# A change to a kernel

A Trainium2 kernel in raw Bass. Each change is traced through the code before it is run; then its result is given, and at the end why.

## The inputs

From the reference program:

~~~python
D_MODEL = 1024
BATCH = 1
SEQ = 512
DEPTH = 2
MEM_LEN = 256
N_EVEN = (DEPTH + 1) // 2
N_ODD = DEPTH // 2
MIX_WIDTH = D_MODEL
EPS = 1e-6
Q_BLOCK = 128
HGRN_DIM = 128
HGRN_WIDTH = MIX_WIDTH // 2
HGRN_HEADS = HGRN_WIDTH // HGRN_DIM
HGRN_CHUNK = 64
DIFF_WIDTH = MIX_WIDTH - HGRN_WIDTH
DIFF_HEADS = 4
DIFF_V_DIM = DIFF_WIDTH // DIFF_HEADS
DIFF_QK_DIM = DIFF_V_DIM // 2
FOX_WIDTH = MIX_WIDTH // 2
FOX_HEADS = 8
FOX_DIM = FOX_WIDTH // FOX_HEADS
CONV_CH = MIX_WIDTH - FOX_WIDTH
CONV_WIDTH = 31
XATTN_HEADS = 4
XATTN_DIM = D_MODEL // XATTN_HEADS
D_FF = 2816
EVEN_IN = 4 * HGRN_WIDTH + 3 * DIFF_WIDTH
EVEN_SPLITS = [HGRN_WIDTH, 2 * HGRN_WIDTH, 3 * HGRN_WIDTH, 4 * HGRN_WIDTH,
               4 * HGRN_WIDTH + DIFF_WIDTH, 4 * HGRN_WIDTH + 2 * DIFF_WIDTH]
ODD_IN = 3 * FOX_WIDTH + FOX_HEADS + 2 * CONV_CH
ODD_SPLITS = [FOX_WIDTH, 2 * FOX_WIDTH, 3 * FOX_WIDTH, 3 * FOX_WIDTH + FOX_HEADS,
              3 * FOX_WIDTH + FOX_HEADS + CONV_CH]
~~~

The reference program's inputs, by name, type and shape:

~~~text
x: float32 [1, 512, 1024]
mem: float32 [1, 256, 1024]
ffn_norm_pre: float32 [2, 2, 1024]
ffn_norm_post: float32 [2, 2, 1024]
ffn_w_gate: float32 [2, 2, 1024, 2816]
ffn_w_up: float32 [2, 2, 1024, 2816]
ffn_w_down: float32 [2, 2, 2816, 1024]
mix_norm_pre: float32 [2, 1024]
mix_norm_post: float32 [2, 1024]
even_w_in: float32 [1, 1024, 3584]
even_w_out: float32 [1, 1024, 1024]
hgrn_lb_logits: float32 [1, 512]
hgrn_norm_g: float32 [1, 512]
diff_lambda: float32 [1, 4, 64]
diff_norm_g: float32 [1, 512]
odd_w_in: float32 [1, 1024, 2568]
odd_w_out: float32 [1, 1024, 1024]
fox_f_bias: float32 [1, 8]
conv_w: float32 [1, 31, 512]
conv_b: float32 [1, 512]
conv_ln_g: float32 [1, 512]
conv_ln_b: float32 [1, 512]
xattn_norm_pre: float32 [2, 1024]
xattn_norm_post: float32 [2, 1024]
mem_norm_g: float32 [2, 1024]
xattn_w_q: float32 [2, 1024, 1024]
xattn_w_kv: float32 [2, 1024, 2048]
xattn_w_o: float32 [2, 1024, 1024]
~~~

## The kernel

This version passes the check below. Parts that the changes do not touch are left out, as marked.

~~~python
import math
from collections import Counter
import numpy as np
import concourse.bass as bass
from concourse import mybir
D = 1024
SEQ = 512
MEM = 256
FF = 2816
DEPTH = 2
assert (DEPTH + 1) // 2 == 1
P = 128
KT = D // P
TT = SEQ // P
MT = MEM // P
EPS = 1e-6
GC = 512
PK = 2
RAW_SLOTS = 4
SPLIT_SLOTS = 4
LOOKAHEAD = 3
HEAD = 128
FOX_HEADS = 8
CONV_W = 31
CONV_T = 4
FF_PASSES = ((0, 6), (6, 5))
NEG = -1e30
FFN_PRE, FFN_POST, MIX_PRE, MIX_POST, X_PRE, X_POST = 0, 32, 64, 80, 96, 112
MEM_G, HGRN_G, DIFF_G, CONV_B, LN_G, LN_B, CONV_TAPS = 128, 144, 148, 152, 156, 160, 164
N_VEC = CONV_TAPS + CONV_W * CONV_T
def stages():
    out = []
    def ffn(l, j):
        for n, (g0, ng) in enumerate(FF_PASSES):
            out.append(("gate_up", l, (j, n), ng, KT // PK))
            out.append(("down", l, (j, n), 2, ng))
    for l in range(DEPTH):
        ffn(l, 0)
        out.append(("even_in", l, None, 7, 4) if l % 2 == 0 else ("odd_in", l, None, 6, 4))
        out.append(("mix_out", l, None, 2, 4))
        out.append(("kv", l, None, 4, 4))
        out.append(("xq", l, None, 2, 4))
        out.append(("xo", l, None, 2, 4))
        ffn(l, 1)
    return out
EVEN_COLS = [("a_f", 512), ("a_q", 0), ("a_g", 1536), ("a_i", 1024), ("b_q", 2048), ("b_k", 2560), ("b_v", 3072)]
ODD_COLS = [("d_a", 1544), ("d_g", 2056), ("c_f", 1536), ("c_q", 0), ("c_k", 512), ("c_v", 1024)]
TOKEN_MAJOR = ("a_i", "b_v", "c_v")
DIFF_STEPS = [(h, b) for h in range(4) for b in range(TT)]
FOX_STEPS = [(h, b) for h in range(4) for b in range(TT)]
X_STEPS = [(h, b) for h in range(2) for b in range(TT)]
LEVELS = [64, 32, 16, 8, 4, 2, 1]
CROSS = [(1, 0), (2, 1), (3, 2), (2, 0), (3, 1), (3, 0)]
def build(nc, A, out):
    f32, f32r, bf16, i8 = mybir.dt.float32, mybir.dt.float32r, mybir.dt.bfloat16, mybir.dt.int8
    ALU, ACT, AX = mybir.AluOpType, mybir.ActivationFunctionType, mybir.AxisListType
    MUL, ADD, SUB = ALU.mult, ALU.add, ALU.subtract
    LAM_INIT = 0.8 - 0.6 * math.exp(-0.3 * 0)
    FLOAT = 4
    top = [(int(nc.sbuf_base) + 511) // 512 * 512]
    def place(name, shape, dt=f32, at=None, size=FLOAT):
        n = (int(np.prod(shape[1:])) * size + 31) // 32 * 32
        if at is None:
            at = top[0]
            top[0] += n
        assert at + n <= nc.sbuf_usable_end, (name, at + n - nc.sbuf_usable_end)
        return nc.alloc_sbuf_tensor_at(name, shape, dt, offset=at)
    NB = 4 * SEQ
    h = place("h", [P, KT, SEQ])
    y_at = top[0]
    y = place("y", [P, KT, SEQ])
    x_at = top[0]
    xhi = place("xhi", [P, KT, SEQ], f32r)
    xlo = place("xlo", [P, KT, SEQ], f32r)
    raw = place("raw", [P, RAW_SLOTS, PK, GC])
    whi = place("whi", [P, SPLIT_SLOTS, PK, GC], f32r)
    wlo = place("wlo", [P, SPLIT_SLOTS, PK, GC], f32r)
    memT = place("memT", [P, KT, MEM])
    ring = place("ring", [P, 4, SEQ])
    rsb = place("rsb", [P, SEQ])
    diag = place("diag", [P, TT, P])
    ident = place("ident", [P, P])
    ones = place("ones", [P, P])
    vec = place("vec", [P, N_VEC])
    neg_half = place("neg_half", [P, 16])
    var = place("var", [P, 16])
    rstd = place("rstd", [P, 16])
    rstd_in = place("rstd_in", [P, TT])
# ... lines 89 to 97 left out
    level_mask = place("level_mask", [P, len(LEVELS) + 1, P], i8, size=1)
# ... lines 99 to 109 left out
    mid_hi = place("mid_hi", [P, 12, SEQ], f32r, at(0))
    mid_lo = place("mid_lo", [P, 12, SEQ], f32r, at(6144))
# ... lines 112 to 114 left out
    a_k = place("a_k", [P, 4, SEQ], f32, at(NB))
    a_q = place("a_q", [P, 4, SEQ], f32, at(2 * NB))
    a_g = place("a_g", [P, 4, SEQ], f32, at(3 * NB))
    a_v = place("a_v", [P, TT, SEQ], f32, at(4 * NB))
    b_q = place("b_q", [P, 4, SEQ], f32, at(5 * NB))
    b_k = place("b_k", [P, 4, SEQ], f32, at(6 * NB))
    b_v = place("b_v", [P, TT, SEQ], f32, at(7 * NB))
    alibi = place("alibi", [4, SEQ], f32r, at(8 * NB))
    soft = place("soft", [P, 4, SEQ], f32, y_at)
    logf = place("logf", [P, 4, SEQ], f32, y_at + NB * FLOAT)
    cross = place("cross", [P, 24, P], f32, y_at)
    lv = place("lv", [P, 2, 4 * SEQ], f32, x_at)
    scoresT = place("scoresT", [P, 16, P], f32, x_at + 2 * NB * FLOAT)
    kd2 = place("kd2", [P, 4, 2, P], f32, x_at + 3 * NB * FLOAT)
    kd3 = place("kd3", [P, 4, P], f32, x_at + (3 * NB + 1024) * FLOAT)
    probs = place("probs", [P, 2, 2, SEQ], f32, x_at)
    probsT = place("probsT", [P, 2 * TT, P], f32, x_at + NB * FLOAT)
    U0 = CONV_W - 1
    UN = CONV_T * (U0 + SEQ)
# ... lines 134 to 147 left out
    PS = nc.alloc_psum_tensor("ps", [P, 8, 512], f32)
    flat = lambda t: t.rearrange("p a b -> p (a b)")
    blocks_of = lambda b0, b1: PS[:, b0:b1, :].rearrange("p a (b j) -> p (a b) j", j=P)
    def sem(name):
        return nc.alloc_semaphore(name)
# ... lines 153 to 155 left out
    hi_made, lo_made, pieces_used = map(sem, ("hi_made", "lo_made", "pieces_used"))
# ... lines 157 to 163 left out
    h_squared, h_summed, ring_squared, ring_summed = map(sem, (
        "h_squared", "h_summed", "ring_squared", "ring_summed"))
    var_ready, rstd_ready, diag_ready, spread_ready, spread_used = map(sem, (
        "var_ready", "rstd_ready", "diag_ready", "spread_ready", "spread_used"))
    gate_scaled, up_scaled, gate_silu, product_ready, mid_hi_ready, mid_lo_ready = map(sem, (
        "gate_scaled", "up_scaled", "gate_silu", "product_ready", "mid_hi_ready", "mid_lo_ready"))
    y_ready, proj_ready, v_ready, y_mixed = map(sem, ("y_ready", "proj_ready", "v_ready", "y_mixed"))
    scores_ready, negmax_ready, exp_done, probs_ready = map(sem, (
        "scores_ready", "negmax_ready", "exp_done", "probs_ready"))
    probsT_ready, probsT_copied, o_ready, o_copied = map(sem, (
        "probsT_ready", "probsT_copied", "o_ready", "o_copied"))
    softplus_ready, level_diff, level_exp, level_ready, level_scores, level_merged = map(sem, (
        "softplus_ready", "level_diff", "level_exp", "level_ready", "level_scores", "level_merged"))
    decay_ready, cross_ready, cross_scores, cross_copied, cum_ready, cum_hi_ready, cum_lo_ready = map(sem, (
        "decay_ready", "cross_ready", "cross_scores", "cross_copied", "cum_ready", "cum_hi_ready", "cum_lo_ready"))
    sigmoid_ready, conv_ready, conv_summed, conv_centred, conv_scaled = map(sem, (
        "sigmoid_ready", "conv_ready", "conv_summed", "conv_centred", "conv_scaled"))
    y_silu = sem("y_silu")
    STAGES = stages()
    total_pieces = sum(ng * n for _, _, _, ng, n in STAGES) - 3 * (DEPTH // 2)
    def group_pieces(kind, g, n):
        return 1 if kind == "odd_in" and ODD_COLS[g][0] == "c_f" else n
    def straight_groups(ng):
        return 2 if ng % 2 == 0 else 1
    def column_name(kind, g):
        return {"even_in": EVEN_COLS, "odd_in": ODD_COLS}[kind][g][0] if kind in ("even_in", "odd_in") else ""
    def from_h(kind, arg):
        return kind in ("even_in", "odd_in", "xq") or (kind == "gate_up" and arg[1] == 0)
    def gain_of(kind, l, arg):
        return {"even_in": MIX_PRE, "odd_in": MIX_PRE, "xq": X_PRE}[kind] + l * KT if kind != "gate_up" else \
            FFN_PRE + (2 * l + arg[0]) * KT
    def ends_sublayer(kind, arg):
        return kind in ("mix_out", "xo") or (kind == "down" and arg[1] == 1)
    def post_gain(kind, l, arg):
        return {"mix_out": MIX_POST, "xo": X_POST}[kind] + l * KT if kind != "down" else \
            FFN_POST + (2 * l + arg[0]) * KT
    def diff_block(i):
        return i // TT, i % TT
    class Engine:
        def __init__(self, eng, chain):
            self.eng, self.chain = eng, chain
            self.made, self.seen, self.last = Counter(), Counter(), None
            self.piece = self.group = 0
        def run(self, ins, s=None, n=1):
            s = self.chain if s is None else s
            self.made[s.name] += n
            ins.then_inc(s, n)
            self.last = (s, self.made[s.name])
        def own(self):
            self.eng.wait_ge(*self.last)
        def await_(self, s, n=1):
            self.seen[s.name] += n
            self.eng.wait_ge(s, self.seen[s.name])
        def release_banks(self):
            self.eng.wait_ge(*self.last).then_inc(bank_free[self.group % 2], 1)
        def group_done(self):
            self.eng.wait_ge(pieces_used, self.piece + SPLIT_SLOTS)
# ... lines 221 to 244 left out
        def load(base, g, halves):
            slot = base % RAW_SLOTS
            sp.wait_ge(lo_made, base + 1 + 4 * g)
            for dst, src in halves(slot):
                sp.dma_start(dst, src).then_inc(raw_full[slot], 16)
        def two_rows(w, k0, c0):
            def halves(slot):
                for i in range(2):
                    yield raw[:, slot, i, :], w[(k0 + i) * P:(k0 + i + 1) * P, c0:c0 + GC]
            return halves
        def gate_and_up(l, j, kp, c0):
            def halves(slot):
                for i, name in enumerate(("ffn_w_gate", "ffn_w_up")):
                    w = A[name][l, j].rearrange("(k p) n -> p k n", p=P)
                    yield raw[:, slot, :, i * 256:(i + 1) * 256], w[:, 2 * kp:2 * kp + 2, bass.ds(c0, 256)]
            return halves
        def forget_rows(w, c0):
            def halves(slot):
                dst = raw[:, slot].rearrange("p a (b n) -> p (a b) n", n=P)
                src = w.rearrange("(k p) n -> p k n", p=P)
                for i in range(2):
                    yield dst[:, 4 * i:4 * i + 4, :], src[:, 4 * i:4 * i + 4, c0:c0 + P]
            return halves
        piece = 0
        for kind, l, arg, ng, np_ in STAGES:
# ... lines 270 to 306 left out
    def _(pool):
        E = Engine(pool, pool_step)
        g = nc.gpsimd
        def on_diagonal(t, pattern):
            E.run(g.memset(t, 0.0))
            E.own()
            E.run(g.affine_select(out=t, in_=t, compare_op=ALU.not_equal, fill=1.0, base=0,
                                  pattern=pattern, channel_multiplier=1))
# ... lines 315 to 330 left out
        E.run(g.affine_select(out=causal_neg[:], in_=causal_neg[:], compare_op=ALU.is_ge, fill=NEG, base=0,
                              pattern=[[-1, P]], channel_multiplier=1))
# ... lines 333 to 346 left out
        def power(n):
            E.await_(var_ready)
            E.run(g.tensor_tensor(rstd[:, 0:n], var[:, 0:n], neg_half[:, 0:n], ALU.pow), rstd_ready)
        power(MT)
        products = 0
        for kind, l, arg, ng, np_ in STAGES:
# ... lines 353 to 355 left out
                def multiply(n):
                    pool.wait_ge(gate_silu, n)
                    pool.wait_ge(up_scaled, n)
                    g.tensor_tensor(up[:], gate[:], up[:], MUL).then_inc(product_ready, 1)
# ... lines 360 to 374 left out
    def _(act):
        E = Engine(act, scalar_step)
        a = nc.scalar.activation
        def split(base, g=0):
            slot = base % RAW_SLOTS
            act.wait_ge(raw_full[slot], 32 * (base // RAW_SLOTS + 1) + 32 * g)
            act.wait_ge(pieces_used, base + 1 + 4 * g)
            a(flat(whi[:, slot]), flat(raw[:, slot]), ACT.Copy).then_inc(hi_made, 1)
        def split_next():
            if E.piece + LOOKAHEAD < total_pieces:
                split(E.piece + LOOKAHEAD)
            E.piece += 1
        def open_input(gain):
            for k in range(KT):
                E.await_(h_ready)
                E.run(a(xhi[:, k, :], h[:, k, :], ACT.Copy, scale=vec[:, gain + k:gain + k + 1]), xhi_ready)
            split(E.piece + LOOKAHEAD)
            for k in range(KT):
                E.run(a(y[:, k, :], h[:, k, :], ACT.Square), h_squared)
        def square_into_ring(src):
            n = E.made[ring_squared.name]
            if n >= 4:
                act.wait_ge(ring_summed, n - 3)
            E.run(a(ring[:, n % 4, :], src, ACT.Square), ring_squared)
        def input_from_y(ready=None):
            for k in range(KT):
                if ready is not None:
                    E.await_(ready)
                E.run(a(xhi[:, k, :], y[:, k, :], ACT.Copy), xhi_ready)
        def memory_input(l):
            for k in range(KT):
                E.run(a(m_hi[:, k, :], memT[:, k, :], ACT.Copy,
                        scale=vec[:, MEM_G + l * KT + k:MEM_G + l * KT + k + 1]), m_hi_ready)
# ... lines 408 to 440 left out
        for kind, l, arg, ng, np_ in STAGES:
# ... lines 442 to 452 left out
            if kind == "gate_up":
                def body(base, g, n, tile, skip_split=False):
                    for kp in range(4):
                        if not (skip_split and kp == 0):
                            split(base + kp + LOOKAHEAD, g)
                    act.wait_ge(gate_scaled, n)
                    a(gate[:], gate[:], ACT.Silu).then_inc(gate_silu, 1)
                    act.wait_ge(product_ready, n)
                    a(mid_hi[:, tile, :], up[:], ACT.Copy).then_inc(mid_hi_ready, 1)
                first = straight_groups(ng)
                for q in range(first):
# ... lines 464 to 468 left out
                mids += ng
                E.made[mid_hi_ready.name] = mids
                E.last = (mid_hi_ready, mids)
                E.piece += 4 * ng
                E.group += ng
                continue
            for g in range(ng):
                for kp in range(group_pieces(kind, g, np_)):
                    if early and g == 0 and kp == 0:
                        E.piece += 1
                    else:
                        split_next()
                bank = 4 * (E.group % 2)
                name = column_name(kind, g)
                if kind in ("mix_out", "xo", "down"):
                    if ends_sublayer(kind, arg):
                        for c in range(4):
                            E.await_(y_ready)
                            square_into_ring(y[:, 4 * g + c, :])
                    else:
# ... lines 489 to 499 left out
                else:
                    E.await_(proj_ready)
                    if name == "a_f":
                        E.run(a(a_k[:], a_b[:], ACT.Sigmoid, scale=-1.0))
# ... lines 504 to 516 left out
                        E.own()
                        E.run(a(c_z[:, 1, :], c_z[:, 1, :], ACT.Ln, bias=ones[0:FOX_HEADS, 0:1]), softplus_ready)
                        E.await_(cum_ready)
                        E.run(a(cum_hi[:], c_z[:, 0, :], ACT.Copy), cum_hi_ready)
                E.group += 1
            if kind == "even_in":
                for n in range(len(LEVELS)):
                    E.await_(level_diff)
                    E.run(a(lv[:, n % 2, :], lv[:, n % 2, :], ACT.Exp), level_exp)
                act.wait_ge(level_scores, len(LEVELS))
                E.run(a(lv[:, 0, :], flat(a_b[:]), ACT.Exp), decay_ready)
                E.run(a(tile_decay[:], a_b[:].rearrange("p h (t j) -> p h t j", j=P)[:, :, :, P - 1], ACT.Exp),
                      decay_ready)
                E.await_(level_diff)
                E.run(a(lv[:, 1, :], lv[:, 1, :], ACT.Exp), decay_ready)
                E.await_(cross_scores)
# ... lines 533 to 560 left out
    def _(dve):
        E = Engine(dve, vector_step)
        v = nc.vector
        def split(base, g=0):
            slot = base % RAW_SLOTS
            dve.wait_ge(hi_made, base + 1 + 4 * g)
            v.tensor_tensor(flat(wlo[:, slot]), flat(raw[:, slot]), flat(whi[:, slot]).bitcast(f32),
                            SUB).then_inc(lo_made, 1)
        def split_next():
            if E.piece + LOOKAHEAD < total_pieces:
                split(E.piece + LOOKAHEAD)
            E.piece += 1
        def make_diag(cols):
            E.run(v.tensor_tensor(diag[:], ident[:].unsqueeze(1).broadcast_to([P, TT, P]),
                                  cols.unsqueeze(2).broadcast_to([P, TT, P]), MUL), diag_ready)
        def variance(src, n, cols):
            E.run(v.tensor_scalar(var[:, 0:cols], src, 1.0 / n, EPS, MUL, ADD), var_ready)
        def input_stats(bank):
            E.await_(h_summed)
            variance(PS[:, bank, 0:TT], D, TT)
            E.await_(rstd_ready)
            E.run(v.tensor_copy(rstd_in[:], rstd[:, 0:TT]))
            make_diag(rstd[:, 0:TT])
        def input_spread(bank):
            E.await_(spread_ready)
            E.run(v.tensor_copy(rsb[:], PS[:, bank + 1, :]), spread_used)
            E.own()
        def input_lo(k, gain=None):
            E.await_(xhi_ready)
            if gain is None:
                E.run(v.tensor_tensor(xlo[:, k, :], y[:, k, :], xhi[:, k, :].bitcast(f32), SUB), xlo_ready)
            else:
                E.run(v.scalar_tensor_tensor(out=xlo[:, k, :], in0=h[:, k, :], scalar=vec[:, gain + k:gain + k + 1],
                                             in1=xhi[:, k, :].bitcast(f32), op0=MUL, op1=SUB), xlo_ready)
        def memory_lo(l):
            for k in range(KT):
                E.await_(m_hi_ready)
                c = MEM_G + l * KT + k
                E.run(v.scalar_tensor_tensor(out=m_lo[:, k, :], in0=memT[:, k, :], scalar=vec[:, c:c + 1],
                                             in1=m_hi[:, k, :].bitcast(f32), op0=MUL, op1=SUB), m_lo_ready)
# ... lines 601 to 617 left out
        def attention(n_steps, nk_of, scale, differential, meanwhile=None):
# ... lines 619 to 646 left out
        E.run(v.tensor_reduce(out=lam[:, 0:2], in_=lam_in[:, 0:4:2, :], axis=AX.X, op=ADD), lam_exp)
# ... lines 648 to 685 left out
        def convolve(n):
            for _ in range(n):
                next(conv_left, None)
# ... lines 689 to 693 left out
        for n_stage, (kind, l, arg, ng, np_) in enumerate(STAGES):
# ... lines 695 to 697 left out
            if kind == "gate_up":
                def body(base, g, n, tile, with_stats=False, bank=0):
# ... lines 700 to 707 left out
                    if started:
                        dve.wait_ge(product_ready, n - 1)
                    v.tensor_tensor(gate[:], PS[:, bank:bank + 2, :],
                                    rsb[:].unsqueeze(1).broadcast_to([P, 2, SEQ]), MUL).then_inc(gate_scaled, 1)
                    if started:
                        dve.wait_ge(mid_lo_ready, n - 1)
                    v.tensor_tensor(up[:], PS[:, bank + 2:bank + 4, :],
                                    rsb[:].unsqueeze(1).broadcast_to([P, 2, SEQ]), MUL).then_inc(up_scaled, 1)
                    dve.wait_ge(up_scaled, n).then_inc(bank_free[bank // 4], 1)
                    dve.wait_ge(mid_hi_ready, n)
                    v.tensor_tensor(mid_lo[:, tile, :], up[:], mid_hi[:, tile, :].bitcast(f32),
                                    SUB).then_inc(mid_lo_ready, 1)
# ... lines 720 to 731 left out
                continue
            if kind == "mix_out":
                memory_lo(l)
            first_bank = 4 * (E.group % 2)
            if kind == "odd_in":
                E.run(v.memset(u[:, :, 0:U0], 0.0))
            for g in range(ng):
                bank = 4 * (E.group % 2)
                name = column_name(kind, g)
                for kp in range(group_pieces(kind, g, np_)):
                    split_next()
                    if stats and g == 0 and kp == 0:
                        input_stats(other)
                    if kind == "odd_in" and g >= 3:
                        convolve(5)
                if stats and g == 0:
                    input_spread(other)
                if kind in ("down", "mix_out", "xo"):
                    E.group_done()
                    for c in range(4):
                        k = 4 * g + c
                        if kind == "down" and arg[1] == 1:
                            E.run(v.tensor_tensor(y[:, k, :], PS[:, bank + c, :], y[:, k, :], ADD), y_ready)
                        else:
                            E.run(v.tensor_copy(y[:, k, :], PS[:, bank + c, :]), y_ready)
                    E.release_banks()
                elif name in TOKEN_MAJOR or (kind == "kv" and g >= 2):
                    pass
# ... lines 760 to 795 left out
                    if name == "d_g":
                        E.await_(sigmoid_ready)
                        E.run(v.tensor_tensor(u[:, :, U0:], u[:, :, U0:], sg[:], MUL))
                        E.own()
                E.group += 1
            if kind == "even_in":
                E.group_done()
                E.run(v.memset(scoresT[:], 0.0))
                bflat = flat(a_b[:])
                def halves(t, L):
                    t = t.rearrange("p (b r j) -> p b r j", r=2, j=L)
                    return t[:, :, 0, :], t[:, :, 1, :]
                def level_sub(n):
                    L = LEVELS[n]
                    nb = 4 * SEQ // (2 * L)
                    left, right = halves(bflat, L)
                    ref = left[:, :, L - 1:L].broadcast_to([P, nb, L])
                    if n >= 2:
                        dve.wait_ge(level_scores, n - 1)
                    dl, dr = halves(lv[:, n % 2, :], L)
                    E.run(v.tensor_tensor(dl, ref, left, SUB))
                    E.run(v.tensor_tensor(dr, right, ref, SUB), level_diff)
                def level_mul(n):
                    L = LEVELS[n]
                    E.await_(level_exp)
                    dl, dr = halves(lv[:, n % 2, :], L)
                    kl, _ = halves(flat(a_k[:]), L)
                    _, qr = halves(flat(a_q[:]), L)
                    E.run(v.tensor_tensor(dl, dl, kl, MUL))
                    E.run(v.tensor_tensor(dr, dr, qr, MUL), level_ready)
                def level_merge(n):
                    E.await_(level_scores)
                    if n:
                        dve.wait_ge(level_merged, n)
                    E.run(v.copy_predicated(scoresT[:], level_mask[:, n, :].unsqueeze(1).broadcast_to([P, 16, P]),
                                            blocks_of(4 * (n % 2), 4 * (n % 2) + 4)), level_merged)
                n_levels = len(LEVELS)
                level_sub(0)
                for n in range(n_levels):
                    if n + 1 < n_levels:
                        level_sub(n + 1)
                    level_mul(n)
                    if n >= 1:
                        level_merge(n - 1)
                level_merge(n_levels - 1)
                level_merge(n_levels)
                b4 = a_b[:].rearrange("p h (t j) -> p (h t) j", j=P)
                E.run(v.tensor_tensor(lv[:, 1, :].rearrange("p (t j) -> p t j", j=P),
                                      b4[:, :, P - 1:P].broadcast_to([P, 16, P]), b4, SUB), level_diff)
                E.await_(decay_ready, 3)
                E.run(v.tensor_tensor(lv[:, 0, :], lv[:, 0, :], flat(a_q[:]), MUL))
                E.run(v.tensor_tensor(lv[:, 1, :], lv[:, 1, :], flat(a_k[:]), MUL))
                E.own()
# ... lines 849 to 906 left out
    def _(pe):
        E = Engine(pe, None)
        mm = nc.tensor.matmul
        def three(out_ap, lh, ll, rh, rl, start, stop):
            mm(out_ap, lh, rl, start=start, stop=False)
            mm(out_ap, ll, rh, start=False, stop=False)
            return mm(out_ap, lh, rh, start=False, stop=stop)
        def spread(bank):
            E.await_(diag_ready)
            for t in range(TT):
                last = mm(PS[:, bank, t * P:(t + 1) * P], ones[:], diag[:, t, :], start=True, stop=True)
            E.run(last, spread_ready)
        def column_sums(bank, c0, tile, start, stop):
            for t in range(TT):
                last = mm(PS[:, bank, c0 + t:c0 + t + 1], tile[:, t * P:(t + 1) * P], ones[:, 0:1],
                          start=start and t == 0, stop=stop and t == TT - 1, skip_group_check=True)
            return last
        unread = [False, False]
        def wait_banks(group):
            if group >= 2:
                pe.wait_ge(bank_free[group % 2], group // 2)
            if unread[group % 2]:
                E.await_(spread_used)
                unread[group % 2] = False
        def attention(n_steps, qk, blocks, pv):
            e0, c0, o0 = E.seen[exp_done.name], E.seen[probsT_copied.name], E.seen[o_copied.name]
            def scores(i):
                if i >= 2:
                    pe.wait_ge(exp_done, e0 + 2 * (i - 1))
                E.run(qk(i), scores_ready)
            scores(0)
            scores(1)
            for i in range(n_steps):
                bl = blocks(i)
                E.await_(probs_ready, len({m for m, _ in bl}))
                if i >= 1:
                    pe.wait_ge(probsT_copied, c0 + i)
                for n, (m, kt) in enumerate(bl):
                    last = nc.tensor.transpose(blocks_of(4, 6)[:, n, :], probs[:, i % 2, m, kt * P:(kt + 1) * P],
                                               ident[:])
                E.run(last, probsT_ready)
                if i + 2 < n_steps:
                    scores(i + 2)
                pe.wait_ge(probsT_copied, c0 + i + 1)
                if i >= 2:
                    pe.wait_ge(o_copied, o0 + i - 1)
                E.run(pv(i, PS[:, 6 + i % 2, :]), o_ready)
            E.seen[exp_done.name] = e0 + 2 * n_steps
            E.seen[probsT_copied.name] = c0 + n_steps
            E.seen[o_copied.name] = o0 + n_steps
            pe.wait_ge(exp_done, e0 + 2 * n_steps)
            pe.wait_ge(o_copied, o0 + n_steps)
        def weights(base, g=0):
            pe.wait_ge(lo_made, base + 1 + RAW_SLOTS + 4 * g)
        def feature_major(slot, kp, n_kp, bank, src_hi, src_lo, k_of, n=SEQ):
            for i in range(PK):
                k = k_of(kp, i)
                for c in range(4):
                    cols = slice(c * P, (c + 1) * P)
                    last = three(PS[:, bank + c, 0:n], whi[:, slot, i, cols], wlo[:, slot, i, cols],
                                 src_hi[:, k, :], src_lo[:, k, :], kp + i == 0, kp == n_kp - 1 and i == PK - 1)
            return last
        def token_major(slot, kp, n_kp, bank, src_hi, src_lo, tiles):
            for i in range(PK):
                k = 2 * kp + i
                for t in range(tiles):
                    toks = slice(t * P, (t + 1) * P)
                    last = three(PS[:, bank + t, :], src_hi[:, k, toks], src_lo[:, k, toks],
                                 whi[:, slot, i, :], wlo[:, slot, i, :], kp + i == 0,
                                 kp == n_kp - 1 and i == PK - 1)
            return last
        def forget_gates(slot, bank):
            w = [t[:, slot].rearrange("p a (b n) -> p (a b) n", n=P) for t in (whi, wlo)]
            for k in range(KT):
                last = three(PS[:, bank, :], w[0][:, k, :], w[1][:, k, :], xhi[:, k, :], xlo[:, k, :],
                             k == 0, k == KT - 1)
            return last
        T = nc.tensor.transpose
        pe.wait_ge(x_loaded, 16)
        pe.wait_ge(consts_ready, 1)
        for k in range(KT):
            for t in range(TT):
                last = T(PS[:, k, t * P:(t + 1) * P], x_in[:, t, k * P:(k + 1) * P], ident[:])
            E.run(last, transposed)
        pe.wait_ge(rows_loaded, 16 * 13)
        pe.wait_ge(h_ready, 1)
        n1 = CONV_TAPS - MEM_G
        n2 = CONV_W * CONV_T
        T(PS[:, 0, 0:P], rows[:, 0, :], ident[:])
        T(PS[:, 0, P:P + n1], rows[0:n1, 1, :], ident[0:n1, 0:n1])
        E.run(T(PS[:, 0, CONV_TAPS:CONV_TAPS + n2], rows[0:n2, 2, :], ident[0:n2, 0:n2]), transposed)
        pe.wait_ge(h_ready, KT)
        E.await_(mem_scaled, MT)
        memo = PS[:, 4:8, :].rearrange("p a (b j) -> p (a b) j", j=MEM)
# ... lines 1001 to 1007 left out
        for kind, l, arg, ng, np_ in STAGES:
# ... lines 1009 to 1014 left out
            if kind == "gate_up":
                def body(base, g, group, n, with_stats=False):
                    bank = 4 * (group % 2)
                    for kp in range(4):
                        weights(base + kp, g)
                        if kp == 0:
                            pe.wait_ge(bank_free[group % 2], group // 2 + n)
                        pe.wait_ge(xlo_ready, x_ready + 2 * kp + 2)
                        slot = (base + kp) % SPLIT_SLOTS
                        feature_major(slot, kp, 4, bank, xhi, xlo, lambda a_, b_: 2 * a_ + b_).then_inc(pieces_used, 1)
                        if with_stats and kp == 2:
                            input_sums(group)
# ... lines 1027 to 1029 left out
                def input_sums(group):
                    wait_banks(group + 1)
                    for k in range(KT):
                        E.await_(h_squared)
                        last = column_sums(4 * ((group + 1) % 2), 0, y[:, k, :], k == 0, k == KT - 1)
                    E.run(last, h_summed)
# ... lines 1036 to 1041 left out
                        body(E.piece + 4 * (first + q), 2 * i, E.group + first + q, i)
                E.piece += 4 * ng
                E.group += ng
                continue
            if kind == "down":
                m0, mids = mids, mids + np_
            for g in range(ng):
                wait_banks(E.group)
                bank = 4 * (E.group % 2)
                other = 4 * ((E.group + 1) % 2)
                name = column_name(kind, g)
                n_kp = group_pieces(kind, g, np_)
                for kp in range(n_kp):
                    weights(E.piece)
                    slot = E.piece % SPLIT_SLOTS
                    if kind == "down":
                        pe.wait_ge(mid_lo_ready, m0 + kp + 1)
                        last = feature_major(slot, kp, n_kp, bank, mid_hi, mid_lo, lambda a_, b_: 2 * a_ + b_)
                    elif kind == "kv":
                        pe.wait_ge(m_lo_ready, E.seen[m_lo_ready.name])
                        last = feature_major(slot, kp, 4, bank, m_hi, m_lo, lambda a_, b_: 2 * a_ + b_, MEM) \
                            if g < 2 else token_major(slot, kp, 4, bank, m_hi, m_lo, MT)
                    else:
                        pe.wait_ge(xlo_ready, x_ready + (KT if name == "c_f" else 2 * kp + 2))
                        last = forget_gates(slot, bank) if name == "c_f" else \
                            token_major(slot, kp, 4, bank, xhi, xlo, TT) if name in TOKEN_MAJOR else \
                            feature_major(slot, kp, 4, bank, xhi, xlo, lambda a_, b_: 2 * a_ + b_)
                    last.then_inc(pieces_used, 1)
                    E.piece += 1
                    if stats and g == 0 and kp == 2:
                        wait_banks(E.group + 1)
# ... lines 1073 to 1086 left out
                for c in range(4):
                    E.await_(ring_squared)
                    E.run(column_sums(other, 0, ring[:, E.made[ring_summed.name] % 4, :], False, c == 3), ring_summed)
                spread(bank + 1)
                unread[bank // 4] = True
            if kind == "even_in":
                for q in range(2):
                    wait_banks(E.group + q)
                for n in range(len(LEVELS) + 1):
                    if n < len(LEVELS):
                        E.await_(level_ready)
                    if n >= 2:
                        pe.wait_ge(level_merged, n - 1)
                    for b in range(16):
                        tok = slice(b * P, (b + 1) * P)
                        lhs, rhs = (lv[:, n % 2, tok],) * 2 if n < len(LEVELS) else \
                            (flat(a_k[:])[:, tok], flat(a_q[:])[:, tok])
                        last = mm(blocks_of(4 * (n % 2), 4 * (n % 2) + 4)[:, b, :], lhs, rhs, start=True, stop=True)
                    E.run(last, level_scores)
                pe.wait_ge(level_merged, len(LEVELS) + 1)
                E.await_(cross_ready)
                kd = lv[:, 1, :].rearrange("p (h t j) -> p h t j", t=TT, j=P)
                for hd in range(4):
                    for n, (i, j) in enumerate(CROSS):
                        key = kd[:, hd, j, :] if i - j == 1 else kd2[:, hd, j, :] if i - j == 2 else kd3[:, hd, :]
                        last = mm(blocks_of(0, 6)[:, 6 * hd + n, :], key,
# ... lines 1113 to 1124 left out
                def qk(i):
                    hd, qb = i // TT, i % TT
                    nk = (qb + 1) * P
                    for m in range(2):
                        o = PS[:, 2 * (i % 2) + m, :]
                        r = slice(64 * m, 64 * m + 64)
                        mm(o[:, 0:nk], b_q[r, hd, qb * P:nk], b_k[r, hd, 0:nk], start=True, stop=False)
                        mm(o[:, 0:nk], head_sel[0:4, hd, :], alibi[:, 0:nk], start=False, stop=False)
                        last = mm(o[:, qb * P:nk], ident_bf[:], causal_neg[:], start=False, stop=True)
                    return last
                def pv(i, o):
                    hd, qb = i // TT, i % TT
                    for kt in range(qb + 1):
                        last = mm(o[:, 0:P], b_v[:, kt, hd * P:(hd + 1) * P], probsT[:, kt, :],
                                  start=kt == 0, stop=kt == qb)
                    return last
# ... lines 1141 to 1152 left out
                def qk(i):
                    pair, qb = i // TT, i % TT
                    nk = (qb + 1) * P
                    for m in range(2):
                        o = PS[:, 2 * (i % 2) + m, :]
                        r = slice(64 * m, 64 * m + 64)
                        sel = head_sel[:, 2 * pair + m, :]
                        mm(o[:, 0:nk], c_q[r, pair, qb * P:nk], c_k[r, pair, 0:nk], start=True, stop=False)
                        mm(o[:, 0:nk], sel, cum_lo[:, 0:nk], start=False, stop=False)
                        mm(o[:, 0:nk], sel, cum_hi[:, 0:nk], start=False, stop=False)
                        last = mm(o[:, qb * P:nk], ident_bf[:], causal_neg[:], start=False, stop=True)
                    return last
                def pv(i, o):
                    pair, qb = i // TT, i % TT
                    for m in range(2):
                        c = (2 * pair + m) * 64
                        for kt in range(qb + 1):
                            last = mm(o[64 * m:64 * m + 64, 0:P], c_v[:, kt, c:c + 64],
                                      probsT[:, m * (qb + 1) + kt, :], start=kt == 0, stop=kt == qb)
                    return last
# ... lines 1173 to 1186 left out
                def qk(i):
                    pair, qb = i // TT, i % TT
                    for m in range(2):
                        for kt in range(2):
                            ft = 2 * (2 * pair + m) + kt
                            last = mm(PS[:, 2 * (i % 2) + m, 0:MEM], x_q[:, ft, qb * P:(qb + 1) * P], x_k[:, ft, :],
                                      start=kt == 0, stop=kt == 1)
                    return last
                def pv(i, o):
                    pair = i // TT
                    for m in range(2):
                        for half in range(2):
                            n = 2 * m + half
                            c = (4 * pair + n) * P
                            for kt in range(MT):
                                last = mm(o[:, n * P:(n + 1) * P], x_v[:, kt, c:c + P], probsT[:, 2 * m + kt, :],
                                          start=kt == 0, stop=kt == MT - 1)
                    return last
# ... lines 1205 to 1212 left out
INPUTS = ["x", "mem", "ffn_norm_pre", "ffn_norm_post", "ffn_w_gate", "ffn_w_up", "ffn_w_down",
# ... lines 1214 to 1216 left out
def kernel(**inputs):
# ... lines 1218 to 1221 left out
    for name in INPUTS:
        a = np.ascontiguousarray(inputs[name])
        arrays[name + "_dram"] = a
        tensors[name] = nc.dram_tensor(name + "_dram", a.shape, mybir.dt.from_np(a.dtype), kind="ExternalInput").ap()
    out = nc.dram_tensor("out_dram", (1, SEQ, D), mybir.dt.float32, kind="ExternalOutput").ap()
# ... lines 1227 to 1230 left out
~~~

## The check

Each version is built for the chip and then run in the instruction-level simulator with its race detector on. The run must end, and the outputs must be finite and agree with the reference within bounds. A version can fail by a data race, a semaphore race, a deadlock, NaN or inf, wrong values, a read of memory that it has not written, or a refusal by the build. The simulator fills memory that was never written with NaN and refuses most reads of bytes that still belong to an earlier tile.

## Change 1, to the kernel above

~~~diff
--- before.py
+++ after.py
@@ -76,6 +76,7 @@
     whi = place("whi", [P, SPLIT_SLOTS, PK, GC], f32r)
     wlo = place("wlo", [P, SPLIT_SLOTS, PK, GC], f32r)
     memT = place("memT", [P, KT, MEM])
+    ring_at = top[0]
     ring = place("ring", [P, 4, SEQ])
     rsb = place("rsb", [P, SEQ])
     diag = place("diag", [P, TT, P])
@@ -123,8 +124,8 @@
     soft = place("soft", [P, 4, SEQ], f32, y_at)
     logf = place("logf", [P, 4, SEQ], f32, y_at + NB * FLOAT)
     cross = place("cross", [P, 24, P], f32, y_at)
-    lv = place("lv", [P, 2, 4 * SEQ], f32, x_at)
-    scoresT = place("scoresT", [P, 16, P], f32, x_at + 2 * NB * FLOAT)
+    lv = place("lv", [P, 2, 4 * SEQ], f32, y_at)
+    scoresT = place("scoresT", [P, 16, P], f32, ring_at)
     kd2 = place("kd2", [P, 4, 2, P], f32, x_at + 3 * NB * FLOAT)
     kd3 = place("kd3", [P, 4, P], f32, x_at + (3 * NB + 1024) * FLOAT)
     probs = place("probs", [P, 2, 2, SEQ], f32, x_at)
@@ -167,7 +168,7 @@
         "var_ready", "rstd_ready", "diag_ready", "spread_ready", "spread_used"))
     gate_scaled, up_scaled, gate_silu, product_ready, mid_hi_ready, mid_lo_ready = map(sem, (
         "gate_scaled", "up_scaled", "gate_silu", "product_ready", "mid_hi_ready", "mid_lo_ready"))
-    y_ready, proj_ready, v_ready, y_mixed = map(sem, ("y_ready", "proj_ready", "v_ready", "y_mixed"))
+    y_tile_done, y_ready, proj_ready, v_ready, y_mixed = map(sem, ("y_tile_done", "y_ready", "proj_ready", "v_ready", "y_mixed"))
     scores_ready, negmax_ready, exp_done, probs_ready = map(sem, (
         "scores_ready", "negmax_ready", "exp_done", "probs_ready"))
     probsT_ready, probsT_copied, o_ready, o_copied = map(sem, (
@@ -181,6 +182,11 @@
     y_silu = sem("y_silu")
     STAGES = stages()
     total_pieces = sum(ng * n for _, _, _, ng, n in STAGES) - 3 * (DEPTH // 2)
+    A_GROUPS = 4
+    def b_pieces(n):
+        return min(2 + 3 * n // 2, 12)
+    def straight(kind, ng):
+        return A_GROUPS if kind == "even_in" else ng
     def group_pieces(kind, g, n):
         return 1 if kind == "odd_in" and ODD_COLS[g][0] == "c_f" else n
     def straight_groups(ng):
@@ -472,7 +478,7 @@
                 E.piece += 4 * ng
                 E.group += ng
                 continue
-            for g in range(ng):
+            for g in range(straight(kind, ng)):
                 for kp in range(group_pieces(kind, g, np_)):
                     if early and g == 0 and kp == 0:
                         E.piece += 1
@@ -520,10 +526,26 @@
                         E.run(a(cum_hi[:], c_z[:, 0, :], ACT.Copy), cum_hi_ready)
                 E.group += 1
             if kind == "even_in":
-                for n in range(len(LEVELS)):
-                    E.await_(level_diff)
-                    E.run(a(lv[:, n % 2, :], lv[:, n % 2, :], ACT.Exp), level_exp)
-                act.wait_ge(level_scores, len(LEVELS))
+                base, done = E.piece, LOOKAHEAD
+                b_bank = 4 * (E.group % 2)
+                def split_to(done, n):
+                    for p in range(done, n):
+                        split(base + p)
+                    return n
+                for n in range(len(LEVELS) + 1):
+                    if n < len(LEVELS):
+                        E.await_(level_diff)
+                        E.run(a(lv[:, n % 2, :], lv[:, n % 2, :], ACT.Exp), level_exp)
+                    done = split_to(done, b_pieces(n) + LOOKAHEAD)
+                done = split_to(done, 12 + LOOKAHEAD)
+                E.piece += 12
+                E.group_done()
+                E.group += 2
+                for t in range(TT):
+                    E.run(a(b_v[:, t, :], PS[:, b_bank + t, :], ACT.Copy, scale=rstd_in[:, t:t + 1]), v_ready)
+                E.release_banks()
+                E.group += 1
+                act.wait_ge(level_scores, 2 * len(LEVELS))
                 E.run(a(lv[:, 0, :], flat(a_b[:]), ACT.Exp), decay_ready)
                 E.run(a(tile_decay[:], a_b[:].rearrange("p h (t j) -> p h t j", j=P)[:, :, :, P - 1], ACT.Exp),
                       decay_ready)
@@ -735,7 +757,7 @@
             first_bank = 4 * (E.group % 2)
             if kind == "odd_in":
                 E.run(v.memset(u[:, :, 0:U0], 0.0))
-            for g in range(ng):
+            for g in range(straight(kind, ng)):
                 bank = 4 * (E.group % 2)
                 name = column_name(kind, g)
                 for kp in range(group_pieces(kind, g, np_)):
@@ -747,9 +769,15 @@
                 if stats and g == 0:
                     input_spread(other)
                 if kind in ("down", "mix_out", "xo"):
-                    E.group_done()
+                    by_tile = ends_sublayer(kind, arg) and g == 1
+                    if not by_tile:
+                        E.group_done()
                     for c in range(4):
                         k = 4 * g + c
+                        if by_tile and c < 3:
+                            E.await_(y_tile_done)
+                        elif by_tile:
+                            E.group_done()
                         if kind == "down" and arg[1] == 1:
                             E.run(v.tensor_tensor(y[:, k, :], PS[:, bank + c, :], y[:, k, :], ADD), y_ready)
                         else:
@@ -799,8 +827,21 @@
                         E.own()
                 E.group += 1
             if kind == "even_in":
-                E.group_done()
                 E.run(v.memset(scoresT[:], 0.0))
+                base, done = E.piece, LOOKAHEAD
+                b_bank = 4 * (E.group % 2)
+                level_bank = 4 - b_bank
+                def split_to(done, n):
+                    for p in range(done, n):
+                        split(base + p)
+                    return n
+                def b_group(dst, bank):
+                    E.piece += 4
+                    E.group_done()
+                    E.run(v.tensor_tensor(dst[:], PS[:, bank:bank + 4, :],
+                                          rsb[:].unsqueeze(1).broadcast_to([P, 4, SEQ]), MUL), proj_ready)
+                    E.release_banks()
+                    E.group += 1
                 bflat = flat(a_b[:])
                 def halves(t, L):
                     t = t.rearrange("p (b r j) -> p b r j", r=2, j=L)
@@ -811,7 +852,7 @@
                     left, right = halves(bflat, L)
                     ref = left[:, :, L - 1:L].broadcast_to([P, nb, L])
                     if n >= 2:
-                        dve.wait_ge(level_scores, n - 1)
+                        dve.wait_ge(level_scores, 2 * (n - 1))
                     dl, dr = halves(lv[:, n % 2, :], L)
                     E.run(v.tensor_tensor(dl, ref, left, SUB))
                     E.run(v.tensor_tensor(dr, right, ref, SUB), level_diff)
@@ -824,21 +865,32 @@
                     E.run(v.tensor_tensor(dl, dl, kl, MUL))
                     E.run(v.tensor_tensor(dr, dr, qr, MUL), level_ready)
                 def level_merge(n):
-                    E.await_(level_scores)
-                    if n:
-                        dve.wait_ge(level_merged, n)
-                    E.run(v.copy_predicated(scoresT[:], level_mask[:, n, :].unsqueeze(1).broadcast_to([P, 16, P]),
-                                            blocks_of(4 * (n % 2), 4 * (n % 2) + 4)), level_merged)
+                    for half in range(2):
+                        E.await_(level_scores)
+                        if n:
+                            dve.wait_ge(level_merged, 2 * n - 1 + half)
+                        bank = level_bank + 2 * half
+                        E.run(v.copy_predicated(scoresT[:, 8 * half:8 * half + 8, :],
+                                                level_mask[:, n, :].unsqueeze(1).broadcast_to([P, 8, P]),
+                                                blocks_of(bank, bank + 2)), level_merged)
                 n_levels = len(LEVELS)
                 level_sub(0)
-                for n in range(n_levels):
+                for n in range(n_levels + 1):
                     if n + 1 < n_levels:
                         level_sub(n + 1)
-                    level_mul(n)
+                    if n < n_levels:
+                        level_mul(n)
                     if n >= 1:
                         level_merge(n - 1)
-                level_merge(n_levels - 1)
+                    done = split_to(done, b_pieces(n) + LOOKAHEAD)
+                    for m, dst in ((4, b_q), (8, b_k)):
+                        if b_pieces(n) >= m > b_pieces(n - 1):
+                            b_group(dst, b_bank)
                 level_merge(n_levels)
+                done = split_to(done, 12 + LOOKAHEAD)
+                E.piece += 4
+                E.group_done()
+                E.group += 1
                 b4 = a_b[:].rearrange("p h (t j) -> p (h t) j", j=P)
                 E.run(v.tensor_tensor(lv[:, 1, :].rearrange("p (t j) -> p t j", j=P),
                                       b4[:, :, P - 1:P].broadcast_to([P, 16, P]), b4, SUB), level_diff)
@@ -966,6 +1018,16 @@
                     last = three(PS[:, bank + c, 0:n], whi[:, slot, i, cols], wlo[:, slot, i, cols],
                                  src_hi[:, k, :], src_lo[:, k, :], kp + i == 0, kp == n_kp - 1 and i == PK - 1)
             return last
+        def last_piece(slot, kp, bank, src_hi, src_lo, k_of):
+            for c in range(4):
+                cols = slice(c * P, (c + 1) * P)
+                for i in range(PK):
+                    k = k_of(kp, i)
+                    last = three(PS[:, bank + c, :], whi[:, slot, i, cols], wlo[:, slot, i, cols],
+                                 src_hi[:, k, :], src_lo[:, k, :], False, i == PK - 1)
+                if c < 3:
+                    E.run(last, y_tile_done)
+            return last
         def token_major(slot, kp, n_kp, bank, src_hi, src_lo, tiles):
             for i in range(PK):
                 k = 2 * kp + i
@@ -1045,7 +1107,7 @@
                 continue
             if kind == "down":
                 m0, mids = mids, mids + np_
-            for g in range(ng):
+            for g in range(straight(kind, ng)):
                 wait_banks(E.group)
                 bank = 4 * (E.group % 2)
                 other = 4 * ((E.group + 1) % 2)
@@ -1054,16 +1116,19 @@
                 for kp in range(n_kp):
                     weights(E.piece)
                     slot = E.piece % SPLIT_SLOTS
+                    by_tile = ends_sublayer(kind, arg) and g == 1 and kp == n_kp - 1
                     if kind == "down":
                         pe.wait_ge(mid_lo_ready, m0 + kp + 1)
-                        last = feature_major(slot, kp, n_kp, bank, mid_hi, mid_lo, lambda a_, b_: 2 * a_ + b_)
+                        last = last_piece(slot, kp, bank, mid_hi, mid_lo, lambda a_, b_: 2 * a_ + b_) if by_tile else \
+                            feature_major(slot, kp, n_kp, bank, mid_hi, mid_lo, lambda a_, b_: 2 * a_ + b_)
                     elif kind == "kv":
                         pe.wait_ge(m_lo_ready, E.seen[m_lo_ready.name])
                         last = feature_major(slot, kp, 4, bank, m_hi, m_lo, lambda a_, b_: 2 * a_ + b_, MEM) \
                             if g < 2 else token_major(slot, kp, 4, bank, m_hi, m_lo, MT)
                     else:
                         pe.wait_ge(xlo_ready, x_ready + (KT if name == "c_f" else 2 * kp + 2))
-                        last = forget_gates(slot, bank) if name == "c_f" else \
+                        last = last_piece(slot, kp, bank, xhi, xlo, lambda a_, b_: 2 * a_ + b_) if by_tile else \
+                            forget_gates(slot, bank) if name == "c_f" else \
                             token_major(slot, kp, 4, bank, xhi, xlo, TT) if name in TOKEN_MAJOR else \
                             feature_major(slot, kp, 4, bank, xhi, xlo, lambda a_, b_: 2 * a_ + b_)
                     last.then_inc(pieces_used, 1)
@@ -1090,20 +1155,45 @@
                 spread(bank + 1)
                 unread[bank // 4] = True
             if kind == "even_in":
+                base = E.piece
+                b_bank = 4 * (E.group % 2)
+                level_bank = 4 - b_bank
+                wait_banks(E.group)
+                def b_piece(p):
+                    g, kp = divmod(p, 4)
+                    if g and kp == 0:
+                        wait_banks(E.group + g + 1)
+                    weights(base + p)
+                    slot = (base + p) % SPLIT_SLOTS
+                    last = token_major(slot, kp, 4, b_bank, xhi, xlo, TT) if g == 2 else \
+                        feature_major(slot, kp, 4, b_bank, xhi, xlo, lambda a_, b_: 2 * a_ + b_)
+                    last.then_inc(pieces_used, 1)
+                done = 0
+                for n in range(len(LEVELS) + 1):
+                    while done < b_pieces(n):
+                        b_piece(done)
+                        done += 1
+                    if n == 0:
+                        wait_banks(E.group + 1)
+                    if n < len(LEVELS):
+                        E.await_(level_ready)
+                    for half in range(2):
+                        if n >= 1:
+                            pe.wait_ge(level_merged, 2 * n - 1 + half)
+                        for b in range(8 * half, 8 * half + 8):
+                            tok = slice(b * P, (b + 1) * P)
+                            lhs, rhs = (lv[:, n % 2, tok],) * 2 if n < len(LEVELS) else \
+                                (flat(a_k[:])[:, tok], flat(a_q[:])[:, tok])
+                            last = mm(blocks_of(level_bank, level_bank + 4)[:, b, :], lhs, rhs, start=True, stop=True)
+                        E.run(last, level_scores)
+                while done < 12:
+                    b_piece(done)
+                    done += 1
+                E.piece += 12
+                E.group += 3
                 for q in range(2):
                     wait_banks(E.group + q)
-                for n in range(len(LEVELS) + 1):
-                    if n < len(LEVELS):
-                        E.await_(level_ready)
-                    if n >= 2:
-                        pe.wait_ge(level_merged, n - 1)
-                    for b in range(16):
-                        tok = slice(b * P, (b + 1) * P)
-                        lhs, rhs = (lv[:, n % 2, tok],) * 2 if n < len(LEVELS) else \
-                            (flat(a_k[:])[:, tok], flat(a_q[:])[:, tok])
-                        last = mm(blocks_of(4 * (n % 2), 4 * (n % 2) + 4)[:, b, :], lhs, rhs, start=True, stop=True)
-                    E.run(last, level_scores)
-                pe.wait_ge(level_merged, len(LEVELS) + 1)
+                pe.wait_ge(level_merged, 2 * (len(LEVELS) + 1))
                 E.await_(cross_ready)
                 kd = lv[:, 1, :].rearrange("p (h t j) -> p h t j", t=TT, j=P)
                 for hd in range(4):
~~~

### Trace

1. The hunks, in diff order.
 - `ring_at` names the byte start of `ring`; `lv` moves from `x_at` to `y_at`, and `scoresT` moves to `ring_at`.
 - A new semaphore `y_tile_done`, and helpers `A_GROUPS`, `b_pieces`, `straight`.
 - ScalarE: the group loop of `even_in` stops after four groups; splits for 12 more pieces interleave with the level Exps; the `b_v` copy follows; the `level_scores` wait becomes 14.
 - VectorE: four straight groups; `by_tile` waits for the last output group; `b_group` evacuates `b_q` and `b_k`; merges run in halves on `level_bank`.
 - TensorE: `last_piece`; `b_piece` interleaved with level scores in halves; `E.group += 3`.

2. Space. `lv` is 2·2048·4 = 16384 bytes, and `y` is 8·512·4 = 16384. `scoresT` is 16·128·4 = 8192, and `ring` is 4·512·4 = 8192. Both fit, and nothing is newly placed.

3. Does `lv` collide with `cross`, which also starts at `y_at` and takes 12288 bytes? `cross` holds results of matmuls that read `lv`. ScalarE has one `E.await_(cross_scores)` outside any loop before the hidden part. The copies into `cross` are left out, so no fault is claimed. `soft` and `logf` share these bytes earlier; `level_sub(0)` comes after the a-groups, and the hidden code of `a_f` holds their readers. `kd2` and `kd3` stay in `xlo`, so they must follow the last b piece: VectorE runs `E.piece += 4; E.group_done()` after `level_merge(n_levels)`, and with the two `b_group` additions that covers all 12 pieces.

4. Does `scoresT` collide with ring traffic? The FFN before `even_in` squares into `ring`, and TensorE sums it before the sublayer's variance, which feeds the new `h`; `memset(scoresT[:], 0.0)` comes four projection groups later. The next printed ring writes, in `mix_out`, wait for `y_ready`, downstream of TensorE's uses. HGRN's own normalisation is left out.

5. Level counters. TensorE increments `level_scores` twice per level and waits `level_merged >= 2n-1+half` for n ≥ 1: level 1 waits for 1 and 2, level 7 for 13 and 14. Merge (n-1, half) is number 2(n-1)+half+1 = 2n-1+half, the same number. `level_sub(2)` waits for 2, so both halves of level 0 are done before `lv[0]` is rewritten; `level_sub(6)` waits for 10. ScalarE's wait of 14 covers level 6, the last reader of `lv[0]`. VectorE's wait before merging half h is its own merge of the same half. These agree.

6. Bank bookkeeping. Let the stage's first group be G, even. After four groups every engine stands at G+4; `b_bank` is 0 and `level_bank` is 4. The first `b_group` releases with group G+4, parity 0; the second with G+5, parity 1, although its data sits in `b_bank`. Is TensorE's wait for `b_v` therefore on the wrong semaphore? `wait_banks(E.group + g + 1)` for g = 1 is group G+6, requiring `bank_free[0] >= (G+6)/2`, reached by `b_q`'s release. For g = 2 it is G+7, requiring `bank_free[1] >= (G+6)/2`: `a_i` gives (G+4)/2 and `b_k`'s release adds one. The parity switch is matched. ScalarE does `E.group += 2` and releases `b_v` as G+6; all engines end at G+7, and `wait_banks(G+8)` requires (G+8)/2, which that release supplies. Level 0 waits for G+5, hence for `a_i`'s release.

7. Can the interleave deadlock? `b_pieces` gives 2, 3, 5, 6, 8, 9, 11, 12. At n = 2 TensorE stalls at piece 4 until `b_q` is evacuated. VectorE first needs level 1 scores (issued after piece 2) and splits through base+7. ScalarE's split of base+7 needs piece base+3 used, issued before the stall. `b_group` fires at n = 2 (5 ≥ 4 > 3), and `b_k` at n = 4 (8 ≥ 8 > 6) with pieces 0 to 7 issued. At the end, splits through base+14 need piece base+10, issued before level 6. No cycle.

8. `last_piece`. For `mix_out` kp = 3, for the last `down` kp = 4, so `start=False` is right in a bank already begun. The first three tiles increment `y_tile_done`; VectorE awaits it for c = 0, 1, 2 and uses `group_done` for c = 3. Each c is its own bank, so TensorE writing bank c+1 does not meet VectorE reading bank c, as the Trainium skill's PSUM page requires by bank and quadrant.

9. Moved waits on ScalarE. The straight loop ends in `else: E.await_(proj_ready)`, followed by `if name == "a_f"`. `await_` adds one to `seen` and waits for that total. Formerly seven groups passed through; `b_q` and `b_k` are neither outputs nor in `TOKEN_MAJOR`. Are their increments still counted? VectorE's `b_group` still does `E.run(..., proj_ready)` for each, two increments. The new ScalarE block awaits `level_diff`, splits, calls `group_done` on `pieces_used`, copies `b_v`; it neither awaits `proj_ready` nor adds to `E.seen[proj_ready.name]`. Unless a branch in lines 489 to 499 formerly excluded those two names, ScalarE's count is 2 short from there on.

10. Where does the shortage bite? With S true increments before `odd_in`, ScalarE has seen S-2. For `d_a` it waits for S-1, for `d_g` for S, already reached before either projection is written. `d_g` should wait for S+2. VectorE's `E.await_(sigmoid_ready)` followed by `u * sg` shows a sigmoid of `sg` made elsewhere after projection; its ScalarE line is in 504 to 516. `c_f` would wait for S+1, `d_a`'s increment, while its `Ln` chain works on `c_z`.

11. Does some other wait order the sigmoid after VectorE's write? ScalarE's last split of the group, p+3, waits for `pieces_used` of p-1 and for a raw load gated by `lo_made` of p-1. VectorE evacuates only after piece p is used. Neither wait reaches that evacuation, so the sigmoid can read `sg` while VectorE has yet to write it. The Trainium skill's overview states that engines run in parallel and synchronise only through semaphores.

12. Weighing. Bank parity, level halves and tile-wise evacuation close. The missing two `proj_ready` counts leave ScalarE's input in layer 1's `d_g`, then `c_f`, unordered with VectorE's write. All those increments come from VectorE, so an unordered data access is the likelier report than a semaphore race; stale values would follow. The reservation is the hidden branches around that `else`. The forecast is a data race.

Verdict before the run: it fails with a data race (chance of passing: 27 in 100).

### Result

The version read memory that it had not written, or went out of bounds.

~~~text
RuntimeError: Attempt to read data for sbuf tensor sg_109 (id: 66) accessed memory that's potentially conflicting with
  - mid_hi_86 (line 67, 
~~~

## Trying a fix

Steps 9 to 11 found this fault: ScalarE no longer counts the two `proj_ready` increments of `b_q` and `b_k`. Its likely `d_g` sigmoid then reads `sg` before VectorE's evacuation, while those bytes still belong to `mid_hi`, as the message says; its text is cut after line 67. The block must await both counts.

~~~diff
--- before.py
+++ after.py
@@ -540,4 +540,5 @@
                 done = split_to(done, 12 + LOOKAHEAD)
                 E.piece += 12
+                E.await_(proj_ready, 2)
                 E.group_done()
                 E.group += 2
~~~

The await adds exactly the two increments of the two `b_group` calls, so later waits again match their own projections. No cycle arises: by then ScalarE has issued every level Exp and every split through base+14, which is all VectorE needs from it for both evacuations. No space changes. The remaining risk is a fault in layer 1 or the values, hidden until now by the early stop. The even stage evidently ran through, which favours a pass. Chance of passing: 86 in 100.

The patched version passed the check.

The pass confirms that the two missing counts were the cause, and the patch cures the fault, though the patched version was not run on a chip. It gives up no overlap: `E.group_done()` next to it already waits for the `b_v` pieces, and TensorE issues those only after VectorE's release behind the `b_k` evacuation. That the reader is the `d_g` sigmoid rests on a left-out line.

## Why change 1 failed

Two rules decide. The check refuses most reads of bytes that still belong to an earlier tile, and a wait covers a write only if its value counts that write or an increment downstream of it. The seven-group loop used to keep the count. A chip would be exposed too: by the Trainium skill's overview, engines run in parallel and synchronise only through semaphores, so the sigmoid could take stale bytes (not run).

The trace in hindsight. Steps 9 to 11 reached the cause; step 12 chose the wrong report. It assumed that "an unordered data access is the likelier report" without asking whose bytes the early read would find. `DEPTH = 2` gives a single odd layer, so the early read precedes the first contents of its tile. The shared area is reused under new names, as `a_k` at `at(NB)` inside the span of the tile at `at(0)` shows, and the check lists a read of another tile's data as its own failure.

Step 6 also took G as even. With `self.group` starting at 0, the first FFN's 6+2+5+2 = 15 groups make it odd unless unseen lines add to it. For odd G, `b_bank` is 4 and `level_bank` 0; the required counts (G+5)/2, (G+7)/2 and (G+7)/2 for groups G+6, G+7 and G+8 are still met, so its conclusion stands. The early `c_f` wait named in step 10 has the same cause, and the restored total mends it in the patched version.

To carry over. When a loop that counts semaphore waits is shortened, check that each engine that waits on the same semaphore later still adds the increments of the removed iterations that are still made to its running total, and follow a shortfall to the first later read that relies on such a wait. If that read precedes the first write of a tile laid over older bytes, expect a refused read rather than a race report.
